# A change to a kernel

A Trainium2 kernel in Tile. Each change is traced through the code before it is run; then its result is given, and at the end why.

## The inputs

From the reference program:

~~~python
D_MODEL = 1024
BATCH = 1
SEQ = 1024
DEPTH = 1
DEC_BATCH = 1
DEC_SEQ = 64
PAST_LEN = 2048
CHUNK = 64
D_MIX = D_MODEL
D_SSM = D_MIX // 2
SSM_GROUP = 16
N_SSM_GROUPS = D_SSM // SSM_GROUP
SSM_STATE = 64
D_ATT = D_MIX - D_SSM
N_HEADS = 4
HEAD_DIM = D_ATT // (2 * N_HEADS)
V_DIM = 2 * HEAD_DIM
D_IN = D_SSM + 3 * D_ATT
N_MEM = 256
N_MEM_HEADS = 4
MEM_HEAD_DIM = D_MODEL // N_MEM_HEADS
D_FF = 2816
Q_BLOCK = 128
EPS = 1e-6
kernel_name = "hymba_s5_diffattn_streaming_step"
F32 = jnp.float32
~~~

The reference program's inputs, by name, type and shape:

~~~text
x_prompt: float32 [1, 1024, 1024]
x_sample: float32 [1, 64, 1024]
cache_attn_k: float32 [1, 1, 2048, 4, 128]
cache_attn_v: float32 [1, 1, 2048, 4, 128]
state_s5_re: float32 [1, 1, 32, 64]
state_s5_im: float32 [1, 1, 32, 64]
cache_mem_k: float32 [1, 1, 256, 4, 256]
cache_mem_v: float32 [1, 1, 256, 4, 256]
mem_prompt: float32 [1, 256, 1024]
g_ffn1: float32 [1, 1024]
w_ffn1_gu: float32 [1, 1024, 5632]
w_ffn1_d: float32 [1, 2816, 1024]
g_mix: float32 [1, 1024]
w_in: float32 [1, 1024, 2048]
ssm_a_re: float32 [1, 32, 64]
ssm_a_im: float32 [1, 32, 64]
ssm_log_dt: float32 [1, 32]
ssm_b_re: float32 [1, 32, 64, 16]
ssm_b_im: float32 [1, 32, 64, 16]
ssm_c_re: float32 [1, 32, 16, 64]
ssm_c_im: float32 [1, 32, 16, 64]
ssm_d: float32 [1, 512]
w_glu: float32 [1, 512, 512]
b_glu: float32 [1, 512]
lambda_q: float32 [1, 2, 64]
lambda_k: float32 [1, 2, 64]
g_subln: float32 [1, 128]
w_out: float32 [1, 1024, 1024]
g_mem: float32 [1, 1024]
g_cross: float32 [1, 1024]
w_cq: float32 [1, 1024, 1024]
w_ck: float32 [1, 1024, 1024]
w_cv: float32 [1, 1024, 1024]
w_co: float32 [1, 1024, 1024]
g_ffn2: float32 [1, 1024]
w_ffn2_gu: float32 [1, 1024, 5632]
w_ffn2_d: float32 [1, 2816, 1024]
g_final: float32 [1024]
~~~

## The kernel

This version passes the check below. Parts that the changes do not touch are left out, as marked.

~~~python
import math
from collections import deque
from contextlib import ExitStack
import concourse.bass as bass
import concourse.tile as tile
from concourse import mybir
from concourse._compat import with_exitstack
F32 = mybir.dt.float32
F32R = mybir.dt.float32r
I32 = mybir.dt.int32
AF = mybir.ActivationFunctionType
ALU = mybir.AluOpType
AX = mybir.AxisListType
P = 128
D = 1024
KT = D // P
# ... lines 17 to 24 stand in the diff
LAM_INIT = 0.8 - 0.6 * math.exp(-0.3 * 0)
SLOPES = [2.0 ** (-8.0 * (i + 1) / 4) for i in range(4)]
TS = 8
# ... lines 28 to 40 stand in the diff
    dr = ctx.enter_context(tc.tile_pool(name="dr", bufs=1, space=bass.MemoryType.DRAM))
    V, A, G, T = nc.vector, nc.scalar, nc.gpsimd, nc.tensor
    load = nc.sync.dma_start
    store = nc.sync.dma_start
    cnt = [0]
# ... lines 46 to 52 stand in the diff
    def small(shape, tag, dt=F32):
        return sp.tile(list(shape), dt, tag=tag, name=nm(tag))
    def const(shape, name, dt=F32):
        return cp.tile(list(shape), dt, tag=name, name=name)
    def dram(shape, name):
        return dr.tile(list(shape), F32, tag=name, name=name)
    bg = deque()
    def pump(n=1):
        while n > 0 and bg:
            try:
                next(bg[0])
                n -= 1
            except StopIteration:
                bg.popleft()
    def pump_all():
        for g in list(bg):
            try:
                next(g)
            except StopIteration:
                bg.remove(g)
    ident = const([P, P], "ident")
    load(out=ident, in_=a["c_ident"])
    ones = const([P, P], "ones")
    V.memset(ones, 1.0)
# ... lines 77 to 114 stand in the diff
        if gcol is None:
            A.copy(hi, src)
            V.tensor_tensor(out=lo, in0=src, in1=hi.bitcast(F32), op=ALU.subtract)
        else:
            A.activation(hi, src, AF.Copy, scale=gcol)
            V.scalar_tensor_tensor(out=lo, in0=src, scalar=gcol, in1=hi.bitcast(F32),
                                   op0=ALU.mult, op1=ALU.subtract)
        return hi, lo
    def rsqrt_mean(ssq, n, shape, tag):
        v, y, t = (small(shape, tag + s) for s in "vyt")
        V.tensor_scalar(out=v, in0=ssq, scalar1=1.0 / n, scalar2=EPS, op0=ALU.mult, op1=ALU.add)
        A.activation(t, v, AF.Sqrt)
        V.reciprocal(y, t)
        V.tensor_tensor(out=t, in0=y, in1=y, op=ALU.mult)
        V.tensor_tensor(out=t, in0=t, in1=v, op=ALU.mult)
        V.tensor_scalar(out=t, in0=t, scalar1=-0.5, scalar2=1.5, op0=ALU.mult, op1=ALU.add)
        V.tensor_tensor(out=y, in0=y, in1=t, op=ALU.mult)
        return y
    def token_bcast(rst):
        rb = row()
        for b, (t0, t1) in enumerate(((0, 4), (4, 8), (8, 9))):
            p = bank()
            for t in range(t0, t1):
                n = P if t < 8 else NS
# ... lines 139 to 145 stand in the diff
            self.acc = None
        def add(self, h):
            if self.acc is None:
                self.acc = row()
                A.activation(self.acc, h, AF.Square)
            else:
                t = row()
                A.activation(t, h, AF.Square)
                G.tensor_tensor(out=self.acc, in0=self.acc, in1=t, op=ALU.add)
        def rstd(self):
            ssq = small([P, 9], "ssq")
            V.memset(ssq, 1.0)
            for t0, t1 in ((0, 4), (4, 8), (8, 9)):
                p = bank()
                for t in range(t0, t1):
                    n = P if t < 8 else NS
                    T.matmul(p[:n, (t - t0) * P:(t - t0 + 1) * P], self.acc[:, t * P:t * P + n], ones,
                             start=True, stop=True)
                n = P if t0 < 8 else NS
                V.tensor_copy(ssq[:n, t0:t1], p.rearrange("p (t n) -> p t n", n=P)[:n, 0:t1 - t0, 0])
            return token_bcast(rsqrt_mean(ssq, D, [P, 9], "rs"))
    gn = row([45, P])
    for i, name in enumerate(("g_ffn1", "g_mix", "g_cross", "g_ffn2", "g_mem")):
        nc.scalar.dma_start(out=gn[8 * i:8 * i + 8], in_=a[name][0].rearrange("(k p) -> k p", p=P))
    nc.scalar.dma_start(out=gn[40:44], in_=a["b_glu"][0].rearrange("(k p) -> k p", p=P))
# ... lines 171 to 174 left out
    A.copy(gc, gp[:, :45])
    g_ffn1, g_mix, g_cross, g_ffn2, g_mem, b_glu = (
        [gc[:, s + k:s + k + 1] for k in range(n)]
# ... lines 178 to 271 stand in the diff
    cf = const([P, 8, NPAIR], "cf")
    apr = const([P, 8, 4, 2, 4], "apr")
    api = const([P, 8, NPAIR], "api")
    apn = const([P, 8, NPAIR], "apn")
    def exp_small(x, y):
        sh = list(x.shape)
        xc, n, r = (row(sh) for _ in range(3))
        e = row(sh, I32)
        V.tensor_scalar(out=xc, in0=x, scalar1=-87.0, scalar2=88.0, op0=ALU.max, op1=ALU.min)
        V.tensor_scalar(out=n, in0=xc, scalar1=1.4426950408889634, scalar2=12582912.0, op0=ALU.mult, op1=ALU.add)
        V.tensor_scalar(out=n, in0=n, scalar1=-12582912.0, scalar2=None, op0=ALU.add)
        V.scalar_tensor_tensor(out=r, in0=n, scalar=-0.693359375, in1=xc, op0=ALU.mult, op1=ALU.add)
        V.scalar_tensor_tensor(out=r, in0=n, scalar=2.12194440054690583e-4, in1=r, op0=ALU.mult, op1=ALU.add)
        V.tensor_scalar(out=xc, in0=r, scalar1=1.0 / 5040, scalar2=None, op0=ALU.mult)
        for c in (1.0 / 720, 1.0 / 120, 1.0 / 24, 1.0 / 6, 0.5, 1.0):
            V.scalar_tensor_tensor(out=xc, in0=xc, scalar=c, in1=r, op0=ALU.add, op1=ALU.mult)
        V.tensor_scalar(out=e, in0=n, scalar1=127.0, scalar2=8388608.0, op0=ALU.add, op1=ALU.mult)
        V.scalar_tensor_tensor(out=y, in0=xc, scalar=1.0, in1=e.bitcast(F32), op0=ALU.add, op1=ALU.mult)
    def s5_params():
# ... lines 291 to 298 left out
        load(out=ldt, in_=a["ssm_log_dt"][0].rearrange("(j q) -> j q", q=2))
        yield
        exp_small(ldt, dt)
        are, aim = tmp[:, 0], tmp[:, 1]
# ... lines 303 to 305 left out
        V.tensor_tensor(out=x.rearrange("j (q p) -> j q p", q=2), in0=are.rearrange("j (q p) -> j q p", q=2),
                        in1=dtb, op=ALU.mult)
        V.tensor_tensor(out=th.rearrange("j (q p) -> j q p", q=2), in0=aim.rearrange("j (q p) -> j q p", q=2),
                        in1=dtb, op=ALU.mult)
        e = tmp[:, 7]
        exp_small(x, e)
        V.tensor_scalar(out=n, in0=th, scalar1=1.0 / (2 * math.pi), scalar2=12582912.0, op0=ALU.mult, op1=ALU.add)
        V.tensor_scalar(out=n, in0=n, scalar1=-12582912.0, scalar2=None, op0=ALU.add)
        V.scalar_tensor_tensor(out=r, in0=n, scalar=-6.28125, in1=th, op0=ALU.mult, op1=ALU.add)
        V.scalar_tensor_tensor(out=r, in0=n, scalar=-0.0019353071795864769, in1=r, op0=ALU.mult, op1=ALU.add)
        lim = 3.1415925
        V.tensor_scalar(out=s, in0=r, scalar1=0.5 * math.pi, scalar2=None, op0=ALU.is_gt)
        V.scalar_tensor_tensor(out=s, in0=s, scalar=-2 * math.pi, in1=r, op0=ALU.mult, op1=ALU.add)
        V.tensor_scalar(out=s, in0=s, scalar1=0.5 * math.pi, scalar2=lim, op0=ALU.add, op1=ALU.min)
        V.tensor_scalar(out=s, in0=s, scalar1=-lim, scalar2=None, op0=ALU.max)
        V.tensor_scalar(out=r, in0=r, scalar1=-lim, scalar2=lim, op0=ALU.max, op1=ALU.min)
        A.activation(x, r, AF.Sin)
        A.activation(th, s, AF.Sin)
        V.tensor_tensor(out=nat[:, 0], in0=e, in1=th, op=ALU.mult)
        V.tensor_tensor(out=nat[:, 1], in0=e, in1=x, op=ALU.mult)
        V.tensor_scalar(out=nat[:, 2], in0=nat[:, 1], scalar1=-1.0, scalar2=None, op0=ALU.mult)
        yield
        V.tensor_tensor(out=x, in0=are, in1=are, op=ALU.mult)
        V.tensor_tensor(out=th, in0=aim, in1=aim, op=ALU.mult)
        V.tensor_tensor(out=x, in0=x, in1=th, op=ALU.add)
        V.reciprocal(n, x)
        V.tensor_scalar(out=r, in0=nat[:, 0], scalar1=-1.0, scalar2=None, op0=ALU.add)
        V.tensor_tensor(out=x, in0=r, in1=are, op=ALU.mult)
        V.tensor_tensor(out=th, in0=nat[:, 1], in1=aim, op=ALU.mult)
        V.tensor_tensor(out=x, in0=x, in1=th, op=ALU.add)
        V.tensor_tensor(out=nat[:, 3], in0=x, in1=n, op=ALU.mult)
        V.tensor_tensor(out=x, in0=nat[:, 1], in1=are, op=ALU.mult)
        V.tensor_tensor(out=th, in0=r, in1=aim, op=ALU.mult)
        V.tensor_tensor(out=x, in0=x, in1=th, op=ALU.subtract)
        V.tensor_tensor(out=nat[:, 4], in0=x, in1=n, op=ALU.mult)
        V.tensor_scalar(out=nat[:, 5], in0=nat[:, 4], scalar1=-1.0, scalar2=None, op0=ALU.mult)
# ... lines 342 to 365 left out
        V.tensor_scalar(out=apn, in0=api, scalar1=-1.0, scalar2=None, op0=ALU.mult)
    id16 = ident[0:16, 0:16]
    def s5_prep(f):
        js = slice(4 * f, 4 * f + 4)
        def coef(i):
            return cf[:, i, js].unsqueeze(2).to_broadcast([P, 4, 16])
        tu = row([P, 2, 2, 4, 16])
# ... lines 373 to 388 left out
        dcol = small([16, 8], "dcol")
        load(out=dcol, in_=a["ssm_d"][0, P * f:P * f + P].rearrange("(g h) -> h g", h=16))
# ... lines 391 to 405 left out
        G.tensor_tensor(out=t[:, 0], in0=bn[:, 0], in1=coef(3), op=ALU.mult)
        G.tensor_tensor(out=t[:, 1], in0=bn[:, 1], in1=coef(3), op=ALU.mult)
        G.tensor_tensor(out=u[:, 0], in0=bn[:, 1], in1=coef(5), op=ALU.mult)
        G.tensor_tensor(out=u[:, 1], in0=bn[:, 0], in1=coef(4), op=ALU.mult)
# ... lines 410 to 421 left out
        store(out=w1_d[f], in_=w1)
        rks = row([P, 8, TS * 16])
        bst = row([P, 8, 16])
        for i in range(2):
            for q in range(2):
                src, dst = slice(64 * q, 64 * q + 64), slice(64 * i, 64 * i + 64)
# ... lines 428 to 440 left out
        V.tensor_tensor(out=dd, in0=id16.unsqueeze(1).to_broadcast([16, 8, 16]),
                        in1=dcol.unsqueeze(2).to_broadcast([16, 8, 16]), op=ALU.mult)
        V.tensor_tensor(out=kall[:, :, 0:16], in0=kall[:, :, 0:16], in1=dd, op=ALU.add)
        z = row([P, 8 * P])
        G.memset(z, 0.0)
        store(out=m_d[f], in_=z.rearrange("p (g m) -> p g m", g=8))
        for s in range(TS):
            store(out=m_d[f, 16 * s:16 * s + 16, :, 16 * s:], in_=kall[:, :, :P - 16 * s])
    lamcol = const([P, 2], "lamcol")
    def diff_lambda():
        lq, lk = row([P, 2, 64]), row([P, 2, 64])
        load(out=lq.rearrange("p m e -> p (m e)"),
                          in_=a["lambda_q"].rearrange("o m e -> o (m e)").to_broadcast([P, P]))
        load(out=lk.rearrange("p m e -> p (m e)"),
                          in_=a["lambda_k"].rearrange("o m e -> o (m e)").to_broadcast([P, P]))
        yield
        V.tensor_tensor(out=lq, in0=lq, in1=lk, op=ALU.mult)
        s, e = small([P, 2], "lam_s"), small([P, 2], "lam_e")
        V.tensor_reduce(out=s, in_=lq, axis=AX.X, op=ALU.add)
        exp_small(s, e)
# ... lines 461 to 467 stand in the diff
        for b, n in ((0, 3), (1, 3), (2, 2)):
            A.copy(dst[:, 3 * b:3 * b + n].rearrange("p g n -> p (g n)"), src[b][:, :n * NC])
    def s5_main(f, u):
        js = slice(4 * f, 4 * f + 4)
        ut, us = row([P, 8, TS, 16]), row([TS, 8, TS, 16])
        w1 = row([P, 4, 2, P])
        load(out=w1, in_=w1_d[f])
        for b in range(2):
            p, q = bank(), bank()
            for s in range(4):
                s8 = 4 * b + s
                tr(p[:, s * P:(s + 1) * P], u[:, s8:NP:TS])
                tr(q[:8, s * P:(s + 1) * P], u[:, NP + s8:NT:TS])
# ... lines 481 to 490 left out
        yield
        p = [bank() for _ in range(3)]
        for i in range(8):
            q, j = i // 4, i % 4
            e = p[i // 3][:, (i % 3) * NC:(i % 3 + 1) * NC]
            for r in range(2):
                T.matmul(e[64 * r:64 * r + 64], w1[:, j, q, 64 * r:64 * r + 64], u8[:, 2 * j + r],
                         start=True, stop=True)
        x = row([P, 8, NC])
# ... lines 500 to 506 stand in the diff
            an = apn[:, i, js].unsqueeze(2).to_broadcast([P, 4, n2])
            V.tensor_tensor(out=t[:, :, :n2], in0=v, in1=ar, op=ALU.mult)
# ... lines 509 to 512 left out
        for i in range(1, 8):
            v = cscale(0, xv[:, :, :, i - 1], 17)
            V.tensor_tensor(out=xv[:, :, :, i], in0=xv[:, :, :, i], in1=v, op=ALU.add)
            if i % 2 == 1:
                yield
        gs = row([P, 8, 19])
        V.memset(gs[:, :, 0:1], 0.0)
        for q in range(2):
            V.tensor_copy(gs[:, 4 * q:4 * q + 4, 17], cf[:, 6 + q, js])
        for c in range(17):
            src = c if c < 16 else 17
# ... lines 524 to 545 left out
        load(out=m, in_=m_d[f])
        load(out=rk, in_=rk_d[f].rearrange("p g s h -> p g (s h)"))
# ... lines 548 to 550 left out
        for b in range(2):
            for n, c0, dst in ((NCP, 0, yt), (TS, NCP, ys)):
                p = bank()
                for g in range(4):
                    g8 = 4 * b + g
                    q = p[:n, g * P:(g + 1) * P]
                    T.matmul(q, u8[:, g8, c0:c0 + n], m[:, g8], start=True, stop=False)
                    T.matmul(q, xs_[:, g8, c0:c0 + n], rk[:, g8], start=False, stop=True)
                A.activation(dst[:, :, 4 * b:4 * b + 4, :],
                             p[:n].rearrange("p (g s h) -> p s g h", g=4, s=TS), AF.Gelu_apprx_tanh)
            yield
        y = row()
        for b in range(2):
# ... lines 564 to 566 left out
            V.tensor_copy(y[:, :NP].rearrange("p (c s) -> p s c", s=TS)[:, 4 * b:4 * b + 4],
                          p.rearrange("p (s c) -> p s c", s=4))
        p = bank()
# ... lines 570 to 576 stand in the diff
        for b in range(2):
            for q in range(2):
                tr(p[:16, (2 * b + q) * P:(2 * b + q + 1) * P], s_fin[:, b, q])
        sf = row([16, 4, P])
        A.copy(sf.rearrange("p b m -> p (b m)"), p[:16])
        for i, name in enumerate(("s5_re_prompt", "s5_im_prompt", "s5_re_sample", "s5_im_sample")):
# ... lines 583 to 594 stand in the diff
    def in_unit(c):
        p = unit(wi[:, :, c * P:(c + 1) * P], xs, pump_all)
        if rb[0] is None:
            rb[0] = st1.rstd()
        return times(p, rb[0])
    def to_tokens(z, zp, zs, out_p, out_s, hd):
        for b in range(2):
# ... lines 602 to 604 left out
            A.copy(zp[:, 4 * b:4 * b + 4].rearrange("p t m -> p (t m)"), p)
        p = bank()
        tr(p[:NS, :P], z[:, NP:NT])
        V.tensor_copy(zs, p[:NS, :P])
        store(out=o[out_p][0, 0, :, hd].rearrange("(t p) e -> p t e", p=P), in_=zp)
        store(out=o[out_s][0, 0, :, hd], in_=zs)
# ... lines 611 to 616 left out
    for hd in range(4):
        k = in_unit(8 + hd)
        pump_all()
        kT.append(k)
        bg.append(to_tokens(k, row([P, 8, P]), row([NS, P]), "new_attn_k_prompt", "attn_k_sample", hd))
        qT.append(in_unit(4 + hd))
# ... lines 623 to 625 left out
        vt.append(row([P, 8, P]))
        bg.append(to_tokens(v, vt[hd], vsr[:, hd], "new_attn_v_prompt", "attn_v_sample", hd))
    pump(1000)
    s5_final_states()
    ysp = [split(y) for y in yT]
    wglu = a["w_glu"][0].rearrange("(k p) m -> p k m", p=P)
# ... lines 632 to 639 stand in the diff
    id2 = const([P, 64], "id2")
    V.tensor_tensor(out=id2, in0=ident[:, 0:64], in1=ident[:, 64:128], op=ALU.add)
    class Head:
        pass
    def head_start(hd):
        s = Head()
        s.hd, s.k, s.q, s.v = hd, kT[hd], qT[hd], vt[hd]
        s.ks = [row([P, NP], F32R) for _ in range(2)]
        for m in range(2):
            lo_, hi_ = slice(64 * (1 - m), 64 * (1 - m) + 64), slice(64 * m, 64 * m + 64)
            A.copy(s.ks[m][hi_], s.k[hi_, :NP])
# ... lines 651 to 657 stand in the diff
        return s
    def q_stack(s, i):
        s.qs[i // 2] = row([P, 2, 2, 256], F32R)
        qs = s.qs[i // 2]
        c = slice(i * P, i * P + 256)
        for m in range(2):
            lo_, hi_ = slice(64 * (1 - m), 64 * (1 - m) + 64), slice(64 * m, 64 * m + 64)
            A.copy(qs[hi_, m, 0], s.q[hi_, c])
            G.tensor_copy(qs[lo_, m, 0], s.q[hi_, c])
            V.tensor_tensor(out=qs[hi_, m, 1], in0=s.q[hi_, c], in1=qs[hi_, m, 0].bitcast(F32), op=ALU.subtract)
            G.memset(qs[lo_, m, 1].bitcast(F32), 0.0)
    class Item:
        pass
    def scores(s, i):
# ... lines 672 to 676 left out
        for m in range(2):
            w = row([P, NP])
            for j, (c0, c1) in enumerate(cut):
# ... lines 680 to 683 left out
                c1 = min(c1, nk)
# ... lines 685 to 690 left out
            A.activation(w[:, :nk], w[:, :nk], AF.Exp, bias=mn[:, 2 * m:2 * m + 1], scale=-1.0,
                         accum_out=it.ss[:, m:m + 1])
# ... lines 693 to 697 left out
        V.scalar_tensor_tensor(out=it.r[:, 2:3], in0=it.ss[:, 0:1], scalar=it.r[:, 1:2], in1=lamcol[:, 1:2],
                               op0=ALU.mult, op1=ALU.mult)
        V.scalar_tensor_tensor(out=it.pm[0][:, :it.nk], in0=it.pm[1][:, :it.nk], scalar=it.r[:, 2:3],
                               in1=it.pm[0][:, :it.nk], op0=ALU.mult, op1=ALU.add)
    def transposes(it):
        it.wt = row([P, 8, P])
        for c in range(0, it.i + 1, 4):
# ... lines 705 to 708 left out
            A.copy(it.wt[:, c:c + n].rearrange("p c m -> p (c m)"), p[:, :n * P])
    def values(it):
        s, i = it.s, it.i
        p = bank()
        for c in range(i + 1):
            T.matmul(p[:, :P], it.wt[:, c], s.v[:, c], start=(c == 0), stop=(c == i))
        V.tensor_scalar(out=s.oh[:, i], in0=p[:, :P], scalar1=it.r[:, 0:1], scalar2=None, op0=ALU.mult)
# ... lines 716 to 723 stand in the diff
        kc = a["cache_attn_k"][0, 0, :, hd].rearrange("(b t p) e -> b p t e", p=P, b=2)
        vc = a["cache_attn_v"][0, 0, :, hd].rearrange("(b t p) e -> b p t e", p=P, b=2)
        mn, ss = small([P, 8], "mn4"), small([P, 4], "ss4")
        sc = []
        kr = row([P, 8, P])
        load(out=kr, in_=kc[0])
        yield
        for b in range(2):
            if b == 0:
                kr2 = row([P, 8, P])
                load(out=kr2, in_=kc[1])
            kct, bias = row([P, 8, P]), row([P, NP + NS * b])
            load(out=bias, in_=a["c_bias_s"][hd, :, NP * b:NP * b + NP + NS * b])
# ... lines 737 to 744 left out
            for c in range(2 + b):
# ... lines 746 to 748 left out
                V.tensor_tensor_reduce(out=w[:, c * 512:c * 512 + n], in0=p[:, :n], in1=bias[:, c * 512:c * 512 + n],
                                       scale=-0.125, scalar=BIG, op0=ALU.add, op1=ALU.min,
                                       accum_out=mn[:, 2 * b + c:2 * b + c + 1])
            sc.append(w)
            yield
        V.tensor_reduce(out=mn[:, 5:6], in_=mn[:, 0:5], axis=AX.X, op=ALU.min)
        for b in range(2):
            A.activation(sc[b], sc[b], AF.Exp, bias=mn[:, 5:6], scale=-1.0, accum_out=ss[:, b:b + 1])
        V.tensor_tensor(out=ss[:, 2:3], in0=ss[:, 0:1], in1=ss[:, 1:2], op=ALU.add)
        V.reciprocal(ss[:, 3:4], ss[:, 2:3])
        V.tensor_tensor(out=ss[64:, 3:4], in0=ss[64:, 3:4], in1=lamcol[64:, 1:2], op=ALU.mult)
        V.tensor_scalar(out=comb, in0=id2, scalar1=ss[:, 3:4], scalar2=None, op0=ALU.mult)
# ... lines 761 to 764 left out
        pts = []
        for b in range(2):
            pt = row([P, 8, P])
            for c in range(2):
# ... lines 769 to 772 left out
                (V.tensor_copy if c else A.copy)(pt[:, 4 * c:4 * c + 4].rearrange("p t m -> p (t m)"), p)
            pts.append(pt)
            if b:
                p = bank()
                tr(p[:NS, :P], sc[1][:, NP:])
                A.copy(ptn, p[:NS, :P])
            yield
        po = bank()
        for b in range(2):
            for t in range(8):
                T.matmul(po[:, :P], pts[b][:, t], vr[b][:, t], start=(b == 0 and t == 0), stop=False)
        T.matmul(po[:, :P], ptn, vsr[:, hd], start=False, stop=True)
        A.copy(os_, po[:, :P])
        yield
# ... lines 787 to 795 stand in the diff
        yield
        hi, lo = row(dt=F32R), row(dt=F32R)
        for b in range(3):
            p = bank()
            if b < 2:
                for i in range(4):
                    tr(p[:, i * P:(i + 1) * P], s.oh[:, 4 * b + i])
            else:
                tr(p[:, :NS], osm)
            n = 512 if b < 2 else NS
            c = slice(512 * b, 512 * b + n)
# ... lines 807 to 814 stand in the diff
        if n == 0:
            heads[0] = head_start(0)
            q_stack(heads[0], 0)
        if n < 32:
            if n % 8 == 0:
                bg.append(stream(heads[n // 8]))
            items.append(scores(heads[n // 8], n % 8))
# ... lines 822 to 825 left out
        if 0 <= n - 2 < 32:
            transposes(items[n - 2])
        if 0 <= n - 1 < 32:
            combine(items[n - 1])
        pump_all()
        if 0 <= n - 3 < 32:
            values(items[n - 3])
            items[n - 3] = None
            if (n - 3) % 8 == 7:
                bg.append(subln(heads[(n - 3) // 8]))
    pump(1000)
    for f in range(4):
# ... lines 838 to 844 stand in the diff
    def add_to(m, w, x, src_d, st):
# ... lines 846 to 853 stand in the diff
    def mem_norm():
        mrow = []
        ssm = small([P, 2], "ssm")
        for t in range(2):
            x = row([P, D])
            load(out=x, in_=a["mem_prompt"][0, t * P:(t + 1) * P])
            mrow.append(x)
        yield
        for t in range(2):
            sq = row([P, D])
            A.activation(sq, mrow[t], AF.Square, accum_out=ssm[:, t:t + 1])
        yield
# ... lines 866 to 871 left out
        for k in range(KT):
# ... lines 873 to 875 left out
            hi, lo = mh[k // 4][:, k % 4], ml[k // 4][:, k % 4]
            A.activation(hi, p[:, :256], AF.Copy, scale=g_mem[k])
            V.scalar_tensor_tensor(out=lo, in0=p[:, :256], scalar=g_mem[k], in1=hi.bitcast(F32),
                                   op0=ALU.mult, op1=ALU.subtract)
            if k % 4 == 3:
                yield
    bg.append(mem_norm())
    for m in range(KT):
        hm = add_to(m, wo, cat, h1_d, st2)
        xs2.append(split(hm, g_cross[m]))
        st2.add(hm)
        store(out=h2_d[m], in_=hm)
        pump()
    pump(1000)
    def mem_proj(w, name):
        wv = w.rearrange("(k p) m -> p k m", p=P)
        feat, tok = [row([P, 4, 256]) for _ in range(2)], [row([P, D]) for _ in range(2)]
# ... lines 893 to 904 stand in the diff
                for u in range(4):
                    tr(p[:, u * P:(u + 1) * P], feat[b][:, u, t * P:(t + 1) * P])
                V.tensor_copy(tok[t][:, 512 * b:512 * b + 512], p)
        for t in range(2):
            store(out=o[name][0, 0, t * P:(t + 1) * P].rearrange("p h e -> p (h e)"), in_=tok[t])
        return feat, tok
    mkT, _ = mem_proj(a["w_ck"][0], "mem_k_prompt")
    _, mv = mem_proj(a["w_cv"][0], "mem_v_prompt")
    wq = a["w_cq"][0].rearrange("(k p) m -> p k m", p=P)
    cq, rb = [], None
    ksT, cv = [None] * 2, [None] * 2
    def cache_prep():
        ck = [row([P, D]) for _ in range(2)]
# ... lines 918 to 934 left out
    for m in range(KT):
        p = unit(wq[:, :, m * P:(m + 1) * P], xs2)
        if rb is None:
            rb = st2.rstd()
        cq.append(times(p, rb))
        pump()
    pump(1000)
    mvs = [split(mv[t]) for t in range(2)]
    oc = [None] * KT
    def c_scores(hd, i):
# ... lines 945 to 947 left out
        for d in range(2):
            c = 2 * hd + d
            T.matmul(p[:n, :256], cq[c][:, i * P:i * P + n], kf[c // 4][:, c % 4], start=(d == 0), stop=(d == 1))
# ... lines 951 to 957 stand in the diff
    ch = {}
    def c_values(hd, i, pe, r, n):
        V.tensor_scalar(out=pe[:n], in0=pe[:n], scalar1=r[:n], scalar2=None, op0=ALU.mult)
        if i == 0:
            ch["pT"] = [(row([P, NP], F32R), row([P, NP], F32R)) for _ in range(2)]
        pT = ch["pT"]
        if i % 4 == 0 and i < 8:
            ch["p"] = [bank(), bank()]
        if i < 8:
            for t in range(2):
                tr(ch["p"][t][:, (i % 4) * P:(i % 4 + 1) * P], pe[:, t * P:(t + 1) * P])
            if i % 4 == 3:
                for t in range(2):
                    hi, lo = (x[:, (i // 4) * 512:(i // 4 + 1) * 512] for x in pT[t])
                    A.copy(hi, ch["p"][t])
                    V.tensor_tensor(out=lo, in0=ch["p"][t], in1=hi.bitcast(F32), op=ALU.subtract)
            return
# ... lines 975 to 987 stand in the diff
                cc = slice(512 * b, 512 * b + 512)
                A.copy(hi[:, cc], pb[b])
                V.tensor_tensor(out=lo[:, cc], in0=pb[b], in1=hi[:, cc].bitcast(F32), op=ALU.subtract)
# ... lines 991 to 997 stand in the diff
        p = bank()
        for d in range(2):
            tr(p[:, d * NS:(d + 1) * NS], osx[:, d * P:(d + 1) * P])
        for d in range(2):
            hi, lo = oc[2 * hd + d]
# ... lines 1003 to 1010 stand in the diff
            q.append(c_scores(hd, i))
            if "osx" in ch and i == 4:
                c_tail(*ch.pop("osx"))
            if len(q) > 2:
                c_values(*q.popleft())
    while q:
        c_values(*q.popleft())
# ... lines 1018 to 1036 stand in the diff
        sq, y = row([P, D]), row([P, D])
        for b in range(2):
            for k in range(4):
                tr(pb[b][:n, k * P:(k + 1) * P], h3[4 * b + k][:, t * P:t * P + n])
            A.activation(sq[:n, 512 * b:512 * b + 512], pb[b][:n], AF.Square, accum_out=ss[:n, b:b + 1])
        V.tensor_tensor(out=ss[:n, 0:1], in0=ss[:n, 0:1], in1=ss[:n, 1:2], op=ALU.add)
        r = rsqrt_mean(ss[:n, 0:1], D, [n, 1], "rf")
        for b in range(2):
# ... lines 1045 to 1061 stand in the diff
    dist = np.abs(i - (np.arange(NP)[None, :] - 896)).astype(np.float32)
    dist[:64, 960:] = 1e30
    q = np.arange(P)[:, None] % NS
# ... lines 1065 to 1071 left out
_INS = ['x_prompt', 'x_sample', 'cache_attn_k', 'cache_attn_v', 'state_s5_re', 'state_s5_im', 'cache_mem_k',
        'cache_mem_v', 'mem_prompt', 'g_ffn1', 'w_ffn1_gu', 'w_ffn1_d', 'g_mix', 'w_in', 'ssm_a_re', 'ssm_a_im',
        'ssm_log_dt', 'ssm_b_re', 'ssm_b_im', 'ssm_c_re', 'ssm_c_im', 'ssm_d', 'w_glu', 'b_glu', 'lambda_q',
        'lambda_k', 'g_subln', 'w_out', 'g_mem', 'g_cross', 'w_cq', 'w_ck', 'w_cv', 'w_co', 'g_ffn2',
# ... lines 1076 to 1096 left out
~~~

## The check

Each version is built for the chip and then run in the instruction-level simulator with its race detector on. The run must end, and the outputs must be finite and agree with the reference within bounds. A version can fail by a data race, a semaphore race, a deadlock, NaN or inf, wrong values, a read of memory that it has not written, or a refusal by the build. The simulator fills memory that was never written with NaN and refuses most reads of bytes that still belong to an earlier tile. Tile gives a tile its slot at its first write; tiles of one tag take their slots in the order in which the code first writes them, while other ready work may be reordered; a deadlock over slots is found when the kernel is built.

## Change 1, to the kernel above

~~~diff
--- before.py
+++ after.py
@@ -17,8 +17,8 @@
 NP = 1024
 NS = 64
 NT = NP + NS
-W = 1092
-CH = W // 3
+CHS = ((0, 364), (364, 726), (726, 1088))
+HT = NT // 2
 DFF = 2816
 NJ = DFF // P
 EPS = 1e-6
@@ -28,13 +28,13 @@
 NC = NT // TS
 NCP = NP // TS
 NPAIR = 16
-NROWS = 38
+NROWS = 35
 BIG = 3.0e38
 @with_exitstack
 def tile_hymba_step(ctx: ExitStack, tc: tile.TileContext, a, o):
     nc = tc.nc
     rows = ctx.enter_context(tc.tile_pool(name="rows", bufs=NROWS))
-    wp = ctx.enter_context(tc.tile_pool(name="wp", bufs=3))
+    wp = ctx.enter_context(tc.tile_pool(name="wp", bufs=5))
     cp = ctx.enter_context(tc.tile_pool(name="cp", bufs=1))
     sp = ctx.enter_context(tc.tile_pool(name="sp", bufs=3))
     ps = ctx.enter_context(tc.tile_pool(name="ps", bufs=8, space=bass.MemoryType.PSUM))
@@ -46,7 +46,7 @@
     def nm(s):
         cnt[0] += 1
         return f"{s}_{cnt[0]}"
-    def row(shape=(P, W), dt=F32):
+    def row(shape=(P, NT), dt=F32):
         return rows.tile(list(shape), dt, tag="r", name=nm("r"))
     def bank():
         return ps.tile([P, 512], F32, tag="b", name=nm("b"))
@@ -77,38 +77,44 @@
     def tr(out, in_):
         n = in_.shape[0]
         T.transpose(out, in_, ident[:n, :n])
-    def load_w(src, kt=KT):
-        raw = wp.tile([P, kt, P], F32, tag="wr", name=nm("wr"), bufs=2)
-        hi = wp.tile([P, kt, P], F32R, tag="wh", name=nm("wh"))
-        lo = wp.tile([P, kt, P], F32R, tag="wl", name=nm("wl"))
+    def half(shape=(P, 512), dt=F32):
+        return wp.tile(list(shape), dt, tag="ws", name=nm("ws"))
+    def w_raw(src):
+        raw = wp.tile([P, 4, P], F32, tag="wr", name=nm("wr"))
         load(out=raw, in_=src)
+        return raw
+    def w_split(raw):
+        hi = wp.tile([P, 4, P], F32R, tag="wh", name=nm("wh"), bufs=7)
+        lo = wp.tile([P, 4, P], F32R, tag="wl", name=nm("wl"), bufs=7)
         A.copy(hi, raw)
         V.tensor_tensor(out=lo, in0=raw, in1=hi.bitcast(F32), op=ALU.subtract)
         return hi, lo
-    def mm3(p, items, n, ch=CH, c0=0):
-        last = n - 1
+    def load_w(src):
+        parts = [w_split(w_raw(src[:, k:k + 4])) for k in range(0, src.shape[1], 4)]
+        return [(hi[:, k], lo[:, k]) for hi, lo in parts for k in range(4)]
+    def mm3(p, items, n, chs, start=True):
         for i, (wh, wl, xh, xl) in enumerate(items):
             for q, (w, x) in enumerate(((wh, xh), (wh, xl), (wl, xh))):
-                for c, pc in enumerate(p):
-                    T.matmul(pc[:, :ch], w, x[:, (c0 + c) * ch:(c0 + c + 1) * ch],
-                             start=(i == 0 and q == 0), stop=(i == last and q == 2))
+                for pc, (c0, c1) in zip(p, chs):
+                    T.matmul(pc[:, :c1 - c0], w, x[:, c0:c1],
+                             start=(start and i == 0 and q == 0), stop=(i == n - 1 and q == 2))
     def unit(wsrc, xs, mid=None):
         n = len(xs)
-        hi, lo = load_w(wsrc, n)
+        w = load_w(wsrc)
         p = [bank() for _ in range(3)]
         def items():
             for k in range(n):
                 if mid and k == n // 2:
                     mid()
-                yield hi[:, k], lo[:, k], *xs[k]
-        mm3(p, items(), n)
+                yield *w[k], *xs[k]
+        mm3(p, items(), n, CHS)
         return p
-    def cols(t, c):
-        return t[:, c * CH:(c + 1) * CH]
+    def chunks(p, t):
+        return [(pc[:, :c1 - c0], t[:, c0:c1]) for pc, (c0, c1) in zip(p, CHS)]
     def times(p, rb):
         z = row()
-        for c in range(3):
-            V.tensor_tensor(out=cols(z, c), in0=p[c][:, :CH], in1=cols(rb, c), op=ALU.mult)
+        for (pc, rc), (_, zc) in zip(chunks(p, rb), chunks(p, z)):
+            V.tensor_tensor(out=zc, in0=pc, in1=rc, op=ALU.mult)
         return z
     def split(src, gcol=None):
         hi, lo = row(src.shape, F32R), row(src.shape, F32R)
@@ -139,7 +145,6 @@
                 tr(p[:, (t - t0) * P:(t - t0) * P + n], rst[:n, t:t + 1].to_broadcast([n, P]))
             n = 512 if b < 2 else NS
             A.copy(rb[:, 512 * b:512 * b + n], p[:, :n])
-        G.memset(rb[:, NT:], 0.0)
         return rb
     class Stats:
         def __init__(self):
@@ -178,94 +183,178 @@
         for s, n in ((0, 8), (8, 8), (16, 8), (24, 8), (32, 8), (40, 4)))
     gsub = const([P, 1], "gsub")
     V.tensor_scalar(out=gsub, in0=gc[:, 44:45], scalar1=1.0 - LAM_INIT, scalar2=None, op0=ALU.mult)
+    hid_d = dram([NJ, P, NT], "hid_d")
+    T1, T2 = slice(0, HT), slice(HT, NT)
+    class Operands:
+        def __init__(self):
+            self.gx = []
+            self.first, self.second, self.c12, self.c34, self.t = [], [], [], [], []
+        def more(self):
+            raise RuntimeError("rows are missing")
+        def feed(self, h, gcol):
+            gx = row()
+            A.activation(gx, h, AF.Copy, scale=gcol)
+            self.gx.append(gx)
+            if len(self.gx) <= 4:
+                r = row([P, 2, HT], F32R)
+                A.copy(r[:, 0], gx[:, T1])
+                V.tensor_tensor(out=r[:, 1], in0=gx[:, T1], in1=r[:, 0].bitcast(F32), op=ALU.subtract)
+                self.first.append(r)
+            else:
+                self.second.append(split(gx))
+        def combine12(self):
+            x1, x2 = self.gx[len(self.t)], self.gx[4 + len(self.t)]
+            t = row()
+            V.tensor_tensor(out=t[:, T1], in0=x1[:, T2], in1=x1[:, T1], op=ALU.subtract)
+            V.tensor_tensor(out=t[:, T2], in0=x2[:, T2], in1=t[:, T1], op=ALU.subtract)
+            self.t.append(t)
+            self.c12.append(split(t))
+        def combine34(self):
+            k = len(self.c34)
+            x1, x2 = self.gx[k], self.gx[4 + k]
+            t = row()
+            V.tensor_tensor(out=t[:, T1], in0=x2[:, T2], in1=x1[:, T2], op=ALU.subtract)
+            V.tensor_tensor(out=t[:, T2], in0=x2[:, T1], in1=self.t[k][:, T2], op=ALU.subtract)
+            self.c34.append(split(t))
+        def get(self, name, k):
+            if name == "b11":
+                while len(self.first) <= k:
+                    self.more()
+                return self.first[k][:, 0], self.first[k][:, 1]
+            kind, c = {"b21": ("second", T1), "b22": ("second", T2), "t1": ("c12", T1), "t2": ("c12", T2),
+                       "t3": ("c34", T1), "t4": ("c34", T2)}[name]
+            got = getattr(self, kind)
+            while len(got) <= k:
+                {"second": self.more, "c12": self.combine12, "c34": self.combine34}[kind]()
+            return got[k][0][:, c], got[k][1][:, c]
+    def ffn(ops, w_gu, w_d, st_in, rows_fn, on_row=None, on_chunk=None):
+        wg = w_gu.rearrange("(k p) m -> p k m", p=P)
+        hc = ((0, HT // 2), (HT // 2, HT))
+        hw = HT // 2
+        rb = None
+        def prod(w, name, p=None):
+            start = p is None
+            if start:
+                p = [bank(), bank()]
+            mm3(p, ((w[0][:, k], w[1][:, k], *ops.get(name, k)) for k in range(4)), 4, hc, start)
+            return p
+        def parts(p, t):
+            return [(p[c][:, :hw], t[:, c * hw:(c + 1) * hw]) for c in range(2)]
+        def out(p, t):
+            for pc, tc_ in parts(p, t):
+                A.copy(tc_, pc)
+        def add(p, t):
+            for pc, tc_ in parts(p, t):
+                V.tensor_tensor(out=tc_, in0=pc, in1=tc_, op=ALU.add)
+        for j in range(NJ):
+            a1, a2 = wg[:, :, j * P:(j + 1) * P], wg[:, :, DFF + j * P:DFF + (j + 1) * P]
+            a11, a12 = w_raw(a1[:, 0:4]), w_raw(a1[:, 4:8])
+            a21, a22 = w_raw(a2[:, 0:4]), w_raw(a2[:, 4:8])
+            s1, s2, s3, s4 = (half([P, 4, P]) for _ in range(4))
+            G.tensor_tensor(out=s1, in0=a21, in1=a22, op=ALU.add)
+            G.tensor_tensor(out=s2, in0=s1, in1=a11, op=ALU.subtract)
+            G.tensor_tensor(out=s4, in0=a12, in1=s2, op=ALU.subtract)
+            G.tensor_tensor(out=s3, in0=a11, in1=a21, op=ALU.subtract)
+            gate, up = row(), row()
+            x = prod(w_split(a11), "b11")
+            out(x, gate[:, T1])
+            z = prod(w_split(a12), "b21")
+            add(z, gate[:, T1])
+            y = prod(w_split(s1), "t1")
+            out(y, up[:, T2])
+            prod(w_split(s2), "t2", x)
+            out(x, gate[:, T2])
+            prod(w_split(s4), "b22", y)
+            add(y, gate[:, T2])
+            prod(w_split(s3), "t3", x)
+            out(x, up[:, T1])
+            V.tensor_tensor(out=up[:, T2], in0=up[:, T2], in1=up[:, T1], op=ALU.add)
+            z = prod(w_split(a22), "t4")
+            add(z, up[:, T1])
+            if j == 0:
+                rb = st_in.rstd()
+            V.tensor_tensor(out=gate, in0=gate, in1=rb, op=ALU.mult)
+            V.tensor_tensor(out=up, in0=up, in1=rb, op=ALU.mult)
+            A.activation(gate, gate, AF.Silu)
+            G.tensor_tensor(out=up, in0=up, in1=gate, op=ALU.mult)
+            store(out=hid_d[j], in_=up)
+        h = rows_fn()
+        blocks = [range(j, min(j + 4, NJ)) for j in range(0, NJ, 4)]
+        def hidden(js):
+            r = []
+            for j in js:
+                u = row()
+                load(out=u, in_=hid_d[j])
+                r.append(split(u))
+            return r
+        def residual(pc, hc_):
+            V.scalar_tensor_tensor(out=hc_, in0=pc, scalar=0.5, in1=hc_, op0=ALU.mult, op1=ALU.add)
+        hid = hidden(blocks[0])
+        for b, js in enumerate(blocks):
+            last = b == len(blocks) - 1
+            ws, items = [[None, None] for _ in js], [None] * KT
+            nxt = None
+            for m in range(KT):
+                if m % 4 == 0:
+                    for i, j in enumerate(js):
+                        src = w_d[j * P:(j + 1) * P, 128 * m:128 * m + 512].rearrange("p (k m) -> p k m", k=4)
+                        ws[i][m // 4] = w_split(w_raw(src))
+                items[m] = [(w[m // 4][0][:, m % 4], w[m // 4][1][:, m % 4], *x) for w, x in zip(ws, hid)]
+                if last and on_chunk:
+                    continue
+                p = [bank() for _ in range(3)]
+                mm3(p, items[m], len(js), CHS)
+                for pc, hc_ in chunks(p, h[m]):
+                    residual(pc, hc_)
+                if last and on_row:
+                    on_row(m, h[m])
+                if m == 1 and not last:
+                    nxt = hidden(blocks[b + 1])
+                pump()
+            if last and on_chunk:
+                chs = ((0, 512), (512, 832), (832, 1088))
+                for c, (c0, c1) in enumerate(chs):
+                    for m in range(KT):
+                        p = bank()
+                        mm3([p], items[m], len(js), ((c0, c1),))
+                        residual(p[:, :c1 - c0], h[m][:, c0:c1])
+                        pump()
+                    on_chunk(c, h)
+            hid = nxt
     st0 = Stats()
-    xt, h = [], []
+    h0_d = dram([KT, P, NT], "h0_d")
+    xt = []
     xsm = row([NS, D])
-    for k in range(2):
+    def load_x(k):
         x = row([P, 8, P])
         load(out=x, in_=a["x_prompt"][0, :, k * P:(k + 1) * P].rearrange("(t p) c -> p t c", p=P))
         xt.append(x)
+    for k in range(2):
+        load_x(k)
     nc.scalar.dma_start(out=xsm, in_=a["x_sample"][0])
-    class FirstOperands:
-        def __init__(self):
-            self.xs = []
-        def __len__(self):
-            return KT
-        def __getitem__(self, k):
-            while len(self.xs) < min(k + 2, KT):
-                self.make(len(self.xs))
-            return self.xs[k]
-        def make(self, k):
+    class FirstOperands(Operands):
+        def more(self):
+            k = len(self.gx)
             if k + 2 < KT:
-                x = row([P, 8, P])
-                load(out=x, in_=a["x_prompt"][0, :, (k + 2) * P:(k + 3) * P].rearrange("(t p) c -> p t c", p=P))
-                xt.append(x)
+                load_x(k + 2)
             hk = row()
             for b in range(2):
                 p = bank()
                 for t in range(4):
                     tr(p[:, t * P:(t + 1) * P], xt[k][:, 4 * b + t])
-                V.tensor_copy(hk[:, 512 * b:512 * b + 512], p)
+                (V.tensor_copy if b else A.copy)(hk[:, 512 * b:512 * b + 512], p)
             p = bank()
             tr(p[:, :NS], xsm[:, k * P:(k + 1) * P])
-            A.copy(hk[:, NP:NT], p[:, :NS])
-            G.memset(hk[:, NT:], 0.0)
-            h.append(hk)
-            self.xs.append(split(hk, g_ffn1[k]))
+            V.tensor_copy(hk[:, NP:NT], p[:, :NS])
+            self.feed(hk, g_ffn1[k])
             st0.add(hk)
-    def ffn(h, xs, w_gu, w_d, st_in, on_row=None, on_chunk=None):
-        wg = w_gu.rearrange("(k p) m -> p k m", p=P)
-        rb = [None]
-        def proj(c0):
-            p = unit(wg[:, :, c0:c0 + P], xs)
-            if rb[0] is None:
-                rb[0] = st_in.rstd()
-            return times(p, rb[0])
-        def gate(j):
-            s = proj(j * P)
-            A.activation(s, s, AF.Silu)
-            return s
-        def up(j, s):
-            u = proj(DFF + j * P)
-            G.tensor_tensor(out=u, in0=u, in1=s, op=ALU.mult)
-            return split(u)
-        def residual(m, c, p):
-            V.scalar_tensor_tensor(out=cols(h[m], c), in0=p[:, :CH], scalar=0.5, in1=cols(h[m], c),
-                                   op0=ALU.mult, op1=ALU.add)
-        def down(js, hid):
-            last = js[-1] == NJ - 1
-            ws = [load_w(w_d[j * P:(j + 1) * P].rearrange("p (k m) -> p k m", k=8)) for j in js]
-            items = [[(w[0][:, m], w[1][:, m], x[0], x[1]) for w, x in zip(ws, hid)] for m in range(KT)]
-            if last and on_chunk:
-                for c in range(3):
-                    for m in range(KT):
-                        p = bank()
-                        mm3([p], items[m], len(js), c0=c)
-                        residual(m, c, p)
-                    on_chunk(c)
-                return
-            for m in range(KT):
-                p = [bank() for _ in range(3)]
-                mm3(p, items[m], len(js))
-                for c in range(3):
-                    residual(m, c, p[c])
-                if last and on_row:
-                    on_row(m)
-        pend = None
-        for j0 in range(0, NJ, 2):
-            js, hid = [j0, j0 + 1], []
-            for j in js:
-                s = gate(j)
-                pump()
-                if pend:
-                    down(*pend)
-                    pend = None
-                hid.append(up(j, s))
-                pump()
-            pend = (js, hid)
-            if callable(h):
-                h = h()
-        down(*pend)
+            store(out=h0_d[k], in_=hk)
+    def reload(src):
+        r = []
+        for k in range(KT):
+            r.append(row())
+            load(out=r[k], in_=src[k])
+        return r
     w1_d = dram([4, P, 4, 2, P], "w1_d")
     rk_d = dram([4, P, 8, TS, 16], "rk_d")
     m_d = dram([4, P, 8, P], "m_d")
@@ -461,7 +550,7 @@
         V.tensor_tensor(out=s[:, 0:1], in0=e[:, 1:2], in1=e[:, 0:1], op=ALU.subtract)
         V.tensor_scalar(out=lamcol[:, 1:2], in0=s[:, 0:1], scalar1=-LAM_INIT, scalar2=None, op0=ALU.add)
         V.memset(lamcol[:, 0:1], 1.0)
-    y_d = dram([4, P, W], "y_d")
+    y_d = dram([4, P, NT], "y_d")
     yT = [None] * 4
     s_fin = const([P, 2, 2, NPAIR], "s_fin")
     def three(dst, src):
@@ -500,7 +589,8 @@
         three(x, p)
         yield
         xv = x.rearrange("p r (s i) -> p r s i", i=8)
-        t, u = small([P, 8, 17], "sct", F32), small([P, 8, 17], "scu", F32)
+        tu = half([P, 2, 8, 17])
+        t, u = tu[:, 0], tu[:, 1]
         def cscale(i, v, n2):
             ar = apr[:, i, f].rearrange("p q j -> p (q j)").unsqueeze(2).to_broadcast([P, 8, n2])
             ai = api[:, i, js].unsqueeze(2).to_broadcast([P, 4, n2])
@@ -570,7 +660,6 @@
         for s in range(TS):
             tr(p[:, s * TS:(s + 1) * TS], ys[:, s].rearrange("p g h -> p (g h)"))
         V.tensor_copy(y[:, NP:NT].rearrange("p (c s) -> p s c", s=TS), p[:, :NS].rearrange("p (s c) -> p s c", s=TS))
-        G.memset(y[:, NT:], 0.0)
         yT[f] = y
     def s5_final_states():
         p = bank()
@@ -583,12 +672,12 @@
             store(out=o[name][0, 0].rearrange("(j q) p -> j (q p)", q=2), in_=sf[:, i])
     bg.extend([s5_params(), diff_lambda()] + [s5_prep(f) for f in range(4)])
     st1 = Stats()
-    h1_d, xs = dram([KT, P, W], "h1_d"), []
-    def mix_row(m):
-        xs.append(split(h[m], g_mix[m]))
-        st1.add(h[m])
-        store(out=h1_d[m], in_=h[m])
-    ffn(h, FirstOperands(), a["w_ffn1_gu"][0], a["w_ffn1_d"][0], st0, on_row=mix_row)
+    h1_d, xs = dram([KT, P, NT], "h1_d"), []
+    def mix_row(m, h):
+        xs.append(split(h, g_mix[m]))
+        st1.add(h)
+        store(out=h1_d[m], in_=h)
+    ffn(FirstOperands(), a["w_ffn1_gu"][0], a["w_ffn1_d"][0], st0, lambda: reload(h0_d), on_row=mix_row)
     pump(1000)
     wi = a["w_in"][0].rearrange("(k p) m -> p k m", p=P)
     rb = [None]
@@ -632,8 +721,8 @@
     for f in range(4):
         p = unit(wglu[:, :, f * P:(f + 1) * P], ysp)
         s = row()
-        for c in range(3):
-            A.activation(cols(s, c), p[c][:, :CH], AF.Sigmoid, bias=b_glu[f])
+        for pc, sc_ in chunks(p, s):
+            A.activation(sc_, pc, AF.Sigmoid, bias=b_glu[f])
         V.tensor_tensor(out=s, in0=s, in1=yT[f], op=ALU.mult)
         store(out=y_d[f], in_=s)
     cat = [None] * 8
@@ -651,7 +740,7 @@
             V.tensor_tensor(out=s.ks[m][lo_], in0=s.k[hi_, :NP], in1=s.ks[m][hi_].bitcast(F32), op=ALU.subtract)
         s.bias = row([P, NP])
         load(out=s.bias, in_=a["c_bias_p"][hd])
-        s.oh, s.hx = row([P, 8, P]), row([P, 6, P])
+        s.oh, s.hx = row([P, 8, P]), row([P, 4, P])
         s.ssq = small([P, 9], "ssq")
         s.qs = [None] * 4
         V.memset(s.ssq, 1.0)
@@ -716,8 +805,8 @@
         A.activation(p[:, P:2 * P], p[:, :P], AF.Square, scale=it.r[:, 0:1], accum_out=s.ssq[:, i:i + 1])
     def stream(s):
         hd, hx = s.hd, s.hx
-        osm, comb, ptn, os_, junk = hx[:NS, 0], hx[:, 2, :NS], hx[:NS, 3], hx[:, 4], hx[:NS, 5]
-        qs = hx[:, 1]
+        qs, os_, osm, comb = hx[:, 0], hx[:, 1], hx[:NS, 2], hx[:, 3, :NS]
+        ptn = hx[:NS, 0]
         G.memset(qs, 0.0)
         for m in range(2):
             V.tensor_copy(qs[64 * m:64 * m + 64, NS * m:NS * m + NS], s.q[64 * m:64 * m + 64, NP:NT])
@@ -787,9 +876,9 @@
         p = bank()
         T.matmul(p[:NS, :P], comb, os_, start=True, stop=True)
         V.tensor_copy(osm, p[:NS, :P])
-        A.activation(junk, osm, AF.Square, accum_out=s.ssq[:NS, 8:9])
+        A.activation(hx[:NS, 1], osm, AF.Square, accum_out=s.ssq[:NS, 8:9])
     def subln(s):
-        osm = s.hx[:NS, 0]
+        osm = s.hx[:NS, 2]
         rs = rsqrt_mean(s.ssq, P, [P, 9], "rs")
         V.tensor_tensor(out=s.oh, in0=s.oh, in1=rs[:, :8].unsqueeze(2).to_broadcast([P, 8, P]), op=ALU.mult)
         V.tensor_scalar(out=osm, in0=osm, scalar1=rs[:NS, 8:9], scalar2=None, op0=ALU.mult)
@@ -807,8 +896,6 @@
             A.activation(hi[:, c], p[:, :n], AF.Copy, scale=gsub)
             V.scalar_tensor_tensor(out=lo[:, c], in0=p[:, :n], scalar=gsub, in1=hi[:, c].bitcast(F32),
                                    op0=ALU.mult, op1=ALU.subtract)
-        G.memset(hi[:, NT:].bitcast(F32), 0.0)
-        G.memset(lo[:, NT:].bitcast(F32), 0.0)
         cat[4 + s.hd] = (hi, lo)
     heads, items, fin = [None] * 4, [], []
     for n in range(32 + 4):
@@ -838,7 +925,7 @@
         y = row()
         load(out=y, in_=y_d[f])
         cat[f] = split(y)
-    h2_d = dram([KT, P, W], "h2_d")
+    h2_d = dram([KT, P, NT], "h2_d")
     xs2 = []
     wo = a["w_out"][0].rearrange("(k p) m -> p k m", p=P)
     st2 = Stats()
@@ -846,8 +933,8 @@
         hm = row()
         load(out=hm, in_=src_d[m])
         p = unit(w[:, :, m * P:(m + 1) * P], x)
-        for c in range(3):
-            V.tensor_tensor(out=cols(hm, c), in0=p[c][:, :CH], in1=cols(hm, c), op=ALU.add)
+        for pc, hc in chunks(p, hm):
+            V.tensor_tensor(out=hc, in0=pc, in1=hc, op=ALU.add)
         return hm
     mh = [None] * 2
     ml = [None] * 2
@@ -893,12 +980,13 @@
         for b in range(2):
             for u in range(4):
                 c = 4 * b + u
-                wh, wl = load_w(wv[:, :, c * P:(c + 1) * P])
+                wk = load_w(wv[:, :, c * P:(c + 1) * P])
                 p = bank()
                 for k in range(KT):
                     hi, lo = mh[k // 4][:, k % 4], ml[k // 4][:, k % 4]
+                    wh, wl = wk[k]
                     for q, (w_, x_) in enumerate(((wh, hi), (wh, lo), (wl, hi))):
-                        T.matmul(p[:, :256], w_[:, k], x_, start=(k == 0 and q == 0), stop=(k == KT - 1 and q == 2))
+                        T.matmul(p[:, :256], w_, x_, start=(k == 0 and q == 0), stop=(k == KT - 1 and q == 2))
                 A.copy(feat[b][:, u], p[:, :256])
             for t in range(2):
                 p = bank()
@@ -951,7 +1039,7 @@
         mx, ss, r = (small([P, 1], "x" + t) for t in "msr")
         V.tensor_reduce(out=mx[:n], in_=p[:n, :256], axis=AX.X, op=ALU.max)
         V.tensor_scalar(out=mx[:n], in0=mx[:n], scalar1=-1.0 / 16, scalar2=None, op0=ALU.mult)
-        pe = row([P, 256])
+        pe = half([P, 256])
         A.activation(pe[:n], p[:n, :256], AF.Exp, bias=mx[:n], scale=1.0 / 16, accum_out=ss[:n])
         V.reciprocal(r[:n], ss[:n])
         return hd, i, pe, r, n
@@ -975,13 +1063,13 @@
         p = bank()
         for t in range(2):
             tr(p[:, t * NS:(t + 1) * NS], pe[:NS, t * P:(t + 1) * P])
-        pts = row([P, 2, NS])
+        pts = half([P, 2, NS])
         A.copy(pts.rearrange("p t m -> p (t m)"), p[:, :2 * NS])
         for d in range(2):
             c = 2 * hd + d
             pb = [bank(), bank()]
             mm3(pb, [(mvs[t][0][:, c * P:(c + 1) * P], mvs[t][1][:, c * P:(c + 1) * P], pT[t][0], pT[t][1])
-                     for t in range(2)], 2, 512)
+                     for t in range(2)], 2, ((0, 512), (512, 1024)))
             hi, lo = row(dt=F32R), row(dt=F32R)
             oc[c] = (hi, lo)
             for b in range(2):
@@ -991,7 +1079,7 @@
         p = bank()
         for t in range(2):
             T.matmul(p[:NS, :256], pts[:, t], cv[t][:, 256 * hd:256 * hd + 256], start=(t == 0), stop=(t == 1))
-        osx = row([NS, 256])
+        osx = half([NS, 256])
         A.copy(osx, p[:NS, :256])
         ch["osx"] = (hd, osx)
     def c_tail(hd, osx):
@@ -1003,8 +1091,6 @@
             src = p[:, d * NS:(d + 1) * NS]
             A.copy(hi[:, NP:NT], src)
             V.tensor_tensor(out=lo[:, NP:NT], in0=src, in1=hi[:, NP:NT].bitcast(F32), op=ALU.subtract)
-            G.memset(hi[:, NT:].bitcast(F32), 0.0)
-            G.memset(lo[:, NT:].bitcast(F32), 0.0)
     q = deque()
     for hd in range(4):
         for i in range(9):
@@ -1018,19 +1104,14 @@
     c_tail(*ch.pop("osx"))
     wco = a["w_co"][0].rearrange("(k p) m -> p k m", p=P)
     st3 = Stats()
-    h3_d, xs3, h3 = dram([KT, P, W], "h3_d"), [], []
+    h3_d, ops3 = dram([KT, P, NT], "h3_d"), Operands()
     for m in range(KT):
         hm = add_to(m, wco, oc, h2_d, st3)
-        xs3.append(split(hm, g_ffn2[m]))
+        ops3.feed(hm, g_ffn2[m])
         st3.add(hm)
         store(out=h3_d[m], in_=hm)
-    def residual_rows():
-        for m in range(KT):
-            h3.append(row())
-            load(out=h3[m], in_=h3_d[m])
-        return h3
     gf = []
-    def final_tile(t):
+    def final_tile(t, h3):
         n = P if t < 8 else NS
         pb = [bank(), bank()]
         ss = small([P, 2], "fss")
@@ -1045,17 +1126,17 @@
             c = slice(512 * b, 512 * b + 512)
             V.scalar_tensor_tensor(out=y[:n, c], in0=pb[b][:n], scalar=r, in1=gf[0][:n, c], op0=ALU.mult, op1=ALU.mult)
         store(out=o["y_prompt"][0, t * P:(t + 1) * P] if t < 8 else o["y_sample"][0], in_=y[:n])
-    def final_chunk(c):
+    def final_tiles(ts, h3):
+        for t in ts:
+            final_tile(t, h3)
+            yield
+    def final_chunk(c, h3):
         if c == 0:
             gf.append(row([P, D]))
             load(out=gf[0], in_=a["g_final"].unsqueeze(0).to_broadcast([P, D]))
-            return
-        for t in ((0, 1), (2, 3, 4))[c - 1]:
-            final_tile(t)
-        if c == 2:
-            for t in (5, 6, 7, 8):
-                final_tile(t)
-    ffn(residual_rows, xs3, a["w_ffn2_gu"][0], a["w_ffn2_d"][0], st3, on_chunk=final_chunk)
+        bg.append(final_tiles(((0, 1, 2, 3), (4, 5), (6, 7, 8))[c], h3))
+    ffn(ops3, a["w_ffn2_gu"][0], a["w_ffn2_d"][0], st3, lambda: reload(h3_d), on_chunk=final_chunk)
+    pump(1000)
 def _consts():
     import numpy as np
     i = np.arange(P)[:, None]
~~~

### Trace

1. Hunks in order.
- `W`, `CH` give way to `CHS` (364, 362, 362 columns) and `HT` = 544; rows are `NT` = 1088 wide.
- `NROWS` 38 to 35; `wp` bufs 3 to 5.
- Tags: "ws" (new, 5 slots), "wr" (5), "wh" and "wl" (7 each), all 2 KiB; `mm3` takes column pairs and `start`.
- The pad memsets `[:, NT:]` go, here and in four later hunks.
- New `Operands` and `ffn`: seven half-size products per j, two banks each, `hid_d` and `h0_d` in DRAM, down projection in blocks of 4.
- `t`, `u` in `s5_main` and `pe`, `pts`, `osx` move to tag "ws".
- `hx` shrinks to 4 columns, with `ptn` on `qs` and the junk output on `os_`.
- `final_tiles` becomes a background generator.

2. Algebra. With A11 = `a11` etc., B11 = first four k at T1, B12 at T2, B21 and B22 the last four k.
- t1 = B12−B11; t2 = B22−t1; t3 = B22−B12; t4 = B21−t2.
- s1 = A21+A22; s2 = s1−A11; s3 = A11−A21; s4 = A12−s2.
- `gate[:, T1]` = A11B11 + A12B21, correct.
- x = P1+s2·t2; y = s1·t1+s4·B22; `gate[:, T2]` = x+y, the Winograd C12.
- x gains s3·t3; `up[:, T2]` = s1·t1 + that, C22. `up[:, T1]` = x + A22·(B21−t2), C21.

The formulas hold, with fp32 sums split into hi and lo afterwards.

3. PSUM groups. `prod(..., x)` continues with `start` false in x's own two banks. Each `bank()` is a whole bank, so z and y starts clear other banks' bits. The Trainium skill, "PSUM — Partial Sum Buffer", states that on hardware the last-matmul flag changes nothing and a synchronised read of a partial sum is allowed. Widths 272, 364, 362, 512, 320, 256 all fit 512. At j = 0, x (2), z (2), y (2) plus one transpose bank of `more()` stay within 8.

4. SBUF. Rows: 35 × 4352 = 152,320 B. `wp`: (5+5+7+7) × 2048 = 49,152 B. Sum 201,472 B. Before: 38 × 4368 = 165,984 plus "wr" 2 × 4096 and "wh", "wl" 6 × 4096 = 32,768, sum 198,752 B. Growth is 2,720 B; dropping "sct" and "scu" (2 × 3 × 544 = 3,264 B) returns more than that. Space does not grow.

5. "ws" in the gate loop. s1..s4 take four of five slots, written s1, s2, s4, s3. Each is freed by its `w_split` in the same j; s1 of j+1 takes the fifth slot. "wr" holds four raws; `a11` of j+1 takes the fifth, and `a12` of j+1 waits for a raw freed inside j. No cycle arises.

6. Row count, FFN2 feed. Are 35 rows enough while `oc` (16 rows) lives? At the end of m = 7: `gx` 8, `first` 4, `second` 8, `st3.acc` 1, total 21. `oc` is freed after the matmuls of unit m = 7, which need only `oc`, weights and banks. After m = 6: gx 7, first 4, second 6, acc 1 = 18; with `oc` 34; `hm` of m = 7 makes 35. At m = 6: held before 6+4+4+1 = 15, plus 16 = 31; hm 32, gx 33, split 35; the `st3.add` temp waits for `hm`?

7. That question decides something. `st3.add(hm)` does `t = row()` and `A.activation(t, h, AF.Square)`, which reads `hm`; so `hm` cannot be freed before `t` has a slot. At m = 6 the held rows are `oc` 16, gx 7, first 4, second 6 (m = 4, 5, 6), acc 1, `hm` 1 = 35. `t` is the 36th. Which row could be freed?
- `oc` is freed only once the matmuls of unit m = 7 end. Those matmuls write no row tile, so Tile may run them ahead: they need three banks and "wr", "wh", "wl" slots. The banks of m = 6 are already read. Unit 7 uses two "wh" and two "wl" tiles, all earlier ones being free.
- The load of `hm` for m = 7 must wait behind `t` in tag order, but the weight loads carry another tag and count as other ready work.

So unit 7's matmuls can run, release `oc`, and give `t` its slot. The squeeze resolves by reordering, provided no other row survives from cross attention; `cv`, `pT`, `mvs`, `cq` have their last reads before this loop.

8. Row count, gate loop j = 0. Held 21, `gate`, `up` make 23. `combine12` ×4 adds t and a split each: 12, total 35. Tag order by first write: `gate` (out x), then the twelve c12 rows, then `up`. So 35 is reached at `out(y, up[:, T2])`. `combine34` then needs `t = row()` before any `gx` or `self.t` row is freed, as it reads them. Is anything free? `first` is reused for every j; `acc` waits for `st_in.rstd()`, traced at the end of j = 0.

9. Can `acc` be freed early? `rstd` reads `self.acc` only in matmuls into `bank()` tiles, before `token_bcast` asks for its row. But banks share tag "b" and are first written in code order. The order in j = 0 is x, z, y, then the z of `prod(w_split(a22), "t4")`, then the `rstd` banks. That z's first matmul reads `ops.get("t4", 0)`, the `c34` split, which needs the missing row. So `acc` waits behind a bank which waits for the row.

10. Recount at the first `combine34` write for FFN2: gx 8, first 4, second 8, `self.t` 4, c12 8, acc 1, gate 1, up 1 = 35. Release conditions:
- gx[k], gx[4+k], `self.t[k]`: read by `combine34` k, writing the new `t`.
- first, second, c12: read at j = 1..21, whose banks follow the blocked z.
- `gate`: waits on `rb`, a later row. `up`: waits on the t3 product.
- `hm`, `oc`, temps are already excluded.

None frees; the 36th row never gets a slot.

11. FFN1 meets the same count. `FirstOperands` yields gx 8, first 4, second 8, `st0.acc`, gate, 12 combine rows, up = 35; `xt`, `xsm`, `hk` are freed after the eighth `more()`. `gn` is freed after the transposes. The gate loop calls no `pump()`, so no S5 rows add. The block therefore comes at j = 0 of the first FFN, at `V.tensor_tensor(out=t[:, T1], in0=x2[:, T2], in1=x1[:, T2], ...)`.

12. Remaining places, briefly.
- Down projection: a block of 4 takes four "wh" tiles per half, seven slots; old ones free after m = 3. Rows: h 8, hid 8, nxt 8 plus temps.
- `ptn` overwrites `qs` after the score matmuls in program order on one tile; `vsr` pairs with its 64 partitions. The score lines are left out. Junk lands on `os_` after `comb` × `os_` is read.
- `pe` queue: up to three `pe`, one `osx`, one `pts` = 5 slots.
- Final tiles 0–3, 4–5, 6–8 need columns below 512, 768, 1088; chunks end at 512, 832, 1088.

13. Weighing. Algebra and space close. The "r" tag needs 36 live rows at the first `combine34`, with 35 slots, and the one releasable row, `acc`, is held by bank order. This holds on every schedule, and such a slot cycle is found at build. Forecast: deadlock.

Verdict before the run: it deadlocks (chance of passing: 17 in 100).

### Result

The version deadlocked.

~~~text
DeadlockException: Deadlock detected!
Tile ssq_1774_12424 (needed by I-12425, InstMemset from kernel.py::746) is waiting for a slot of tag 'ssq' of pool 'sp' (bufs=3); all of that tag's slots are held by ssq_128_617, ssq_1327_9112, ssq_1693_12176.
Tile dcol_1186_8143 (needed by I-8144, InstDMACopy from kernel.py::479) is waiting for a slot of tag 'dcol' of pool 'sp' (bufs=3); all of that tag's slots are held by dcol_1030_6971, dcol_1108_7557, dcol_952_6385.
Tile r_112_530 (needed by I-531, InstTensorTensor from kernel.py::216) is waiting for a slot of tag 'r' of pool 'rows' (bufs=35); all of that tag's slots are held by r_100_438, r_101_441, r_102_442, r_103_451, r_104_454, r_105_455, r_14_125, r_15_126, r_25_151, r_26_153, r_27_156, r_33_183, r_34_185, r_41_216, r_42_218, r_49_249, r_50_251, r_61_290, r_62_292, r_63_293, r_70_324, r_71_326, r_72_327, r_78_356, r_79_358, r_80_359, r_86_388, r_87_390, r_88_391, r_94_412, r_95_415, r_96_416, r_97_425, r_98_428, r_99_429.
Tile wh_165_839 (needed by I-841, InstTensorCopy from kernel.py::89) is waiting for a slot of tag 'wh' of pool 'wp' (bufs=7); all of that tag's slots are held by wh_110_526, wh_124_585, wh_149_683, wh_153_715, wh_157_747, wh_161_779, wh_163_809.
Tile wr_204_1151 (needed by I-1152, InstDMACopy from kernel.py::84) is waiting for a slot of tag 'wr' of pool 'wp' (bufs=5); all of that tag's slots are held by wr_142_671, wr_171_907, wr_172_909, wr_174_913, wr_203_1149.
If the tiles on a line above must be live at the same time, raise bufs= for their tag or give some of them another tag.
  line 1174, in kernel: with tile.TileContext(nc) as tc:
~~~

## Why change 1 failed

Another version passed the same check. Against the failing version (the hunks that bear on the fault; 3 others are left out):

~~~diff
--- before.py
+++ after.py
@@ -209,6 +209,8 @@
             V.tensor_tensor(out=t[:, T2], in0=x2[:, T2], in1=t[:, T1], op=ALU.subtract)
             self.t.append(t)
             self.c12.append(split(t))
+            if len(self.t) > 1:
+                self.combine34()
         def combine34(self):
             k = len(self.c34)
             x1, x2 = self.gx[k], self.gx[4 + k]
@@ -216,6 +218,7 @@
             V.tensor_tensor(out=t[:, T1], in0=x2[:, T2], in1=x1[:, T2], op=ALU.subtract)
             V.tensor_tensor(out=t[:, T2], in0=x2[:, T1], in1=self.t[k][:, T2], op=ALU.subtract)
             self.c34.append(split(t))
+            self.gx[k] = self.gx[4 + k] = self.t[k] = None
         def get(self, name, k):
             if name == "b11":
                 while len(self.first) <= k:
~~~

Tag "r" has 35 slots after `NROWS = 35`, and j = 0 of the first `ffn` needs a 36th. The deciding rule: a tile takes its slot at its first write, in code order within its tag, and holds it until its last access.

`prod(w_split(s1), "t1")` runs `combine12` four times before any `combine34`. The live rows are then `gx` 8, `first` 4, `second` 8, `acc` 1, `gate` 1, `up` 1, `self.t` 4 and `c12` 8, which makes 35, as many as the message lists. `prod(w_split(s3), "t3", x)` then calls `combine34`, whose `V.tensor_tensor(out=t[:, T1], in0=x2[:, T2], in1=x1[:, T2], ...)` is I-531, waiting for r_112_530.

`gx` and `self.t` wait for `combine34` itself, and the split operands serve every later j. `gate` and `up` need `rb`, and `acc` needs `rstd` banks ordered after the blocked products. The 'ssq', 'dcol', 'wh' and 'wr' waits likely follow from this stall.

The repair `if len(self.t) > 1: self.combine34()` cures it. Each early `combine34` releases `gx[k]`, `gx[4 + k]` and `self.t[k]` and keeps two new rows, so by hand count 33 rows suffice at the tightest point of j = 0. The `= None` line likely releases nothing further (not run alone).

On a chip. The build stops while the instructions are being ordered, so no program exists and nothing reaches a chip.

The trace in hindsight. Steps 8 to 11 decided it. The count of 35 rows, the blocked `combine34` line and its place in the first FFN match the message. The first call comes from the "t3" product, ahead of the "t4" product that step 9 uses.

Step 7 is false in "`oc` is freed only once the matmuls of unit m = 7 end": each `oc[k]` pair is last read by its own 9 matmuls, so `oc[0]` frees first.

Step 7's escape by reordering was a guess. The passing version builds and its printed hunks leave that feed loop alone, but 3 hunks are left out, so the escape is likely and not shown. Step 11's release of `gn` and step 12's `ptn` check rested on left-out lines. The message settles the first, since the 35 counted rows fill its list without `gn`; the second is not settled by what is printed.

To carry over. When a change lowers a tag's `bufs` while adding derived operands that stay live across a loop, count the tag's live tiles at each first write of the first trip. At a full count, check whether any holder's last reader can run without the tile that is waiting.
